# A change to a kernel

A Trainium2 kernel in Tile. Each change is traced through the code before it is run; then its result is given, and at the end why.

## The inputs

From the reference program:

~~~python
D_MODEL = 1024
BATCH = 1
SEQ = 256
DEPTH = 2
HEAD_DIM = D_MODEL // 16
A_HEADS = 4
B_HEADS = 4
C_HEADS = 8
C_KV_HEADS = 2
DIFF_DK = HEAD_DIM // 2
DIFF_DV = HEAD_DIM
CMP_LEN = 32
CMP_STRIDE = 16
CMP_HIDDEN = 2 * HEAD_DIM
SLC_BLOCK = 64
SLC_TOPN = 16
NSA_WINDOW = 512
SWA_WINDOW = 128
QBLK = 128
N_EXPERTS = 8
TOP_K = 2
D_FF_EXPERT = 7 * D_MODEL // 2
D_FF_DENSE = 2816
MOE_BLK = 256
PLE_DIM = 256
LN_EPS = 1e-5
NEG_INF = -1e30
FORCE_SCORE = 1e9
DN_ALPHA = (2 * DEPTH) ** 0.25
DN_BETA = (8 * DEPTH) ** -0.25
N_DENSE = (DEPTH + 1) // 2
N_MOE = DEPTH // 2
PROJ_SIZES = (A_HEADS * HEAD_DIM, 6 * HEAD_DIM, 3 * A_HEADS,
              B_HEADS * 2 * DIFF_DK, B_HEADS * 2 * DIFF_DK, B_HEADS * DIFF_DV,
              C_HEADS * HEAD_DIM, C_KV_HEADS * HEAD_DIM, C_KV_HEADS * HEAD_DIM)
N_PROJ = sum(PROJ_SIZES)
kernel_name = 'hybrid_nsa_diff_swa_moe_deepnorm'
_drawn_inputs = setup_inputs
def setup_inputs(seed: int = 0) -> dict:
    key = jax.random.key(seed)
    keys = iter(jax.random.split(key, 32))
    def nrm(shape, scale):
        return jax.random.normal(next(keys), shape, jnp.float32) * scale
    D = D_MODEL
    return {
        'x': nrm((BATCH, SEQ, D), 1.0),
        'p': nrm((DEPTH, BATCH, SEQ, PLE_DIM), 1.0),
        'w_in': nrm((DEPTH, D, N_PROJ), D ** -0.5),
        'cmp_pos': nrm((DEPTH, 2, CMP_LEN, HEAD_DIM), 0.1),
        'cmp_w1': nrm((DEPTH, 2, CMP_LEN * HEAD_DIM, CMP_HIDDEN), (CMP_LEN * HEAD_DIM) ** -0.5),
        'cmp_w2': nrm((DEPTH, 2, CMP_HIDDEN, HEAD_DIM), CMP_HIDDEN ** -0.5),
        'diff_lambda': nrm((DEPTH, 4, DIFF_DK), 0.1),
        'diff_subln': 1.0 + nrm((DEPTH, DIFF_DV), 0.1),
        'sinks': nrm((DEPTH, C_HEADS), 1.0),
        'w_out': nrm((DEPTH, D, D), D ** -0.5 * DN_BETA),
        'ln1_g': 1.0 + nrm((DEPTH, D), 0.1),
        'ln1_b': nrm((DEPTH, D), 0.02),
        'ffn_w_gate': nrm((N_DENSE, D, D_FF_DENSE), D ** -0.5),
        'ffn_w_up': nrm((N_DENSE, D, D_FF_DENSE), D ** -0.5),
        'ffn_w_down': nrm((N_DENSE, D_FF_DENSE, D), D_FF_DENSE ** -0.5 * DN_BETA),
        'moe_router': nrm((N_MOE, D, N_EXPERTS), D ** -0.5),
        'moe_w_gate': nrm((N_MOE, N_EXPERTS, D, D_FF_EXPERT), D ** -0.5),
        'moe_w_up': nrm((N_MOE, N_EXPERTS, D, D_FF_EXPERT), D ** -0.5),
        'moe_w_down': nrm((N_MOE, N_EXPERTS, D_FF_EXPERT, D), D_FF_EXPERT ** -0.5 * DN_BETA),
        'ln2_g': 1.0 + nrm((DEPTH, D), 0.1),
        'ln2_b': nrm((DEPTH, D), 0.02),
        'ple_gate': nrm((DEPTH, D, D), D ** -0.5),
        'ple_proj': nrm((DEPTH, PLE_DIM, D), PLE_DIM ** -0.5 * DN_BETA),
        'ln3_g': 1.0 + nrm((DEPTH, D), 0.1),
        'ln3_b': nrm((DEPTH, D), 0.02),
    }
def setup_inputs(seed=0):
    import zlib
    import numpy as np
    out = dict(_drawn_inputs(seed))
    spreads = {}
    factors = {'cmp_pos': 4.46, 'diff_lambda': 4.611}
    for name, (base, spread) in spreads.items():
        noise = np.random.default_rng([zlib.crc32(name.encode()), seed]).standard_normal(out[name].shape)
        drawn = base * np.exp(spread * noise) if base else spread * noise
        out[name] = __import__('jax').numpy.asarray(drawn.astype(out[name].dtype))
    for name, factor in factors.items():
        out[name] = (out[name] * factor).astype(out[name].dtype)
    return out
~~~

## The kernel

This version passes the check below. Parts that the changes do not touch are left out, as marked.

~~~python
import math
from contextlib import ExitStack
import concourse.bass as bass
import concourse.tile as tile
from concourse import mybir
from concourse._compat import with_exitstack
F32 = mybir.dt.float32
F32R = mybir.dt.float32r
BF16 = mybir.dt.bfloat16
I32 = mybir.dt.int32
AF = mybir.ActivationFunctionType
OP = mybir.AluOpType
AX = mybir.AxisListType
DEPTH, T, D, P = 2, 256, 1024, 128
NB = T // P
KD = D // P
HD = 64
# ... lines 18 to 22 left out
BIG = 1e30
_S = [2.0 ** (-8.0 * i / 16) for i in range(1, 17)]
SLOPES_C, SLOPES_A, SLOPES_B = _S[:8], _S[8::2], _S[9::2]
GELU = 2.0 * math.sqrt(2.0 / math.pi)
def dram(t, offset, ap):
    return bass.AP(tensor=t.tensor, offset=t.offset + offset, ap=ap)
@with_exitstack
def tile_decoder_trunk(
    ctx: ExitStack, tc: tile.TileContext,
    x, p, w_in, cmp_pos, cmp_w1, cmp_w2, diff_lambda, diff_subln, sinks, w_out, ln1_g, ln1_b,
    ffn_w_gate, ffn_w_up, ffn_w_down, moe_router, moe_w_gate, moe_w_up, moe_w_down, ln2_g, ln2_b,
    ple_gate, ple_proj, ln3_g, ln3_b, out,
):
    nc = tc.nc
    const = ctx.enter_context(tc.tile_pool(name="const", bufs=1))
    ring = ctx.enter_context(tc.tile_pool(name="ring", bufs=6))
    spl = ctx.enter_context(tc.tile_pool(name="spl", bufs=1))
    act = ctx.enter_context(tc.tile_pool(name="act", bufs=1))
    small = ctx.enter_context(tc.tile_pool(name="small", bufs=6))
    psum = ctx.enter_context(tc.tile_pool(name="psum", bufs=1, space=bass.MemoryType.PSUM))
    phase = {}
    def open_phase(name):
        st = ExitStack()
        phase["pool"] = st.enter_context(tc.tile_pool(name=name, bufs=1))
        return st
# ... lines 48 to 54 stand in the diff
        return psum.tile(shape, dt, name="a", tag="a", bufs=4)
    def raw(parts, width):
        t = ring.tile([P, 2048], F32, name="raw", tag="raw")
        for dst, src in parts:
            nc.sync.dma_start(dst(t[:, :width]), src)
        return t[:, :width]
    def split_tiles():
        return (spl.tile([P, 2048], F32R, name="hi", tag="hi", bufs=3),
                spl.tile([P, 2048], F32R, name="lo", tag="lo", bufs=2))
    def split(hi, lo, src):
        nc.scalar.copy(hi, src)
        nc.vector.tensor_sub(lo, src, hi.bitcast(F32))
    def load_split(parts, width):
        t = raw(parts, width)
        hi, lo = split_tiles()
        split(hi[:, :width], lo[:, :width], t)
        return hi, lo
    def mm3(o, lh, ll, rh, rl, start, stop):
        nc.tensor.matmul(o, lh, rh, start=start, stop=False)
        nc.tensor.matmul(o, ll, rh, start=False, stop=False)
        nc.tensor.matmul(o, lh, rl, start=False, stop=stop)
    def w2k(shape=(P, 512), dt=F32):
        return ph(shape, "w2", dt, bufs=6)
    xt = []
    for b in range(NB):
        t = x_tile()
        nc.sync.dma_start(t, x[0, b * P:(b + 1) * P, :])
        xt.append(t)
    ip = const.tile([P, P], F32, name="ip", tag="ip")
    nc.gpsimd.iota(ip, pattern=[[1, P]], base=0, channel_multiplier=-1, allow_small_or_imprecise_dtypes=True)
    ident = const.tile([P, P], F32, name="ident", tag="ident")
    nc.vector.tensor_scalar(ident, ip, 0.0, None, op0=OP.is_equal)
    identb = const.tile([P, P], BF16, name="identb", tag="identb")
    nc.vector.tensor_copy(identb, ident)
    swap = const.tile([P, P], F32, name="swap", tag="swap")
    nc.vector.tensor_copy(swap[:, :HD], ident[:, HD:])
    nc.vector.tensor_copy(swap[:, HD:], ident[:, :HD])
    before = const.tile([P, P], BF16, name="before", tag="before")
    nc.vector.tensor_scalar(before, ip, 0.0, None, op0=OP.is_gt)
# ... lines 94 to 97 left out
    NA, NBB, NCC = 0, 4, 8
    dcmp = const.tile([P, NB, N_CMP], F32, name="dcmp", tag="dcmp")
    nc.gpsimd.iota(dcmp, pattern=[[P, NB], [-16, N_CMP]], base=-31, channel_multiplier=1,
                   allow_small_or_imprecise_dtypes=True)
    mcmp = const.tile([P, NB, N_CMP], F32, name="mcmp", tag="mcmp")
    nc.vector.tensor_scalar(mcmp, dcmp, 0.0, BIG, op0=OP.is_lt, op1=OP.mult)
    nbcmp = const.tile([P, NB, 4, N_CMP], F32, name="nbcmp", tag="nbcmp")
    for h in range(4):
        nc.vector.scalar_tensor_tensor(nbcmp[:, :, h, :], dcmp, SLOPES_A[h], mcmp, op0=OP.mult, op1=OP.add)
    any_cmp = const.tile([P, NB], F32, name="any_cmp", tag="any_cmp")
    nc.vector.tensor_scalar(any_cmp, dcmp[:, :, 0], 0.0, None, op0=OP.is_ge)
    hblk = const.tile([P, 4], F32, name="hblk", tag="hblk")
    nc.gpsimd.iota(hblk, pattern=[[-N_CMP, 4]], base=0, channel_multiplier=1, allow_small_or_imprecise_dtypes=True)
    hblk2 = const.tile([P, 4], F32, name="hblk2", tag="hblk2")
    nc.vector.tensor_scalar(hblk2, hblk, float(N_CMP), None, op0=OP.is_lt)
    nc.vector.scalar_tensor_tensor(hblk, hblk, 0.0, hblk2, op0=OP.is_ge, op1=OP.mult)
    slot_i = const.tile([P, P], F32, name="slot_i", tag="slot_i")
    nc.gpsimd.iota(slot_i, pattern=[[1, P]], base=0, channel_multiplier=0, allow_small_or_imprecise_dtypes=True)
    tie = const.tile([P, N_EXP, N_EXP], F32, name="tie", tag="tie")
    nc.gpsimd.iota(tie, pattern=[[1, N_EXP], [-1, N_EXP]], base=0, channel_multiplier=0,
                   allow_small_or_imprecise_dtypes=True)
# ... lines 119 to 122 left out
    sk = const.tile([P, DEPTH, 8], F32, name="sk", tag="sk")
    sub = const.tile([P, DEPTH, HD], F32, name="sub", tag="sub")
    pos = const.tile([HD, P], F32, name="pos", tag="pos")
    cw2 = const.tile([P, DEPTH, 2, P], F32, name="cw2", tag="cw2")
    rout = const.tile([P, KD, N_EXP], F32, name="rout", tag="rout")
    def load_small():
        nc.sync.dma_start(dl.rearrange("p a b c d -> p (a b c d)"), dram(diff_lambda, 0, [[0, P], [1, DEPTH * 128]]))
        nc.sync.dma_start(sk.rearrange("p a b -> p (a b)"), dram(sinks, 0, [[0, P], [1, DEPTH * 8]]))
        nc.sync.dma_start(sub.rearrange("p a b -> p (a b)"), dram(diff_subln, 0, [[0, P], [1, DEPTH * HD]]))
        nc.sync.dma_start(pos, dram(cmp_pos, 0, [[P, HD], [1, P]]))
        for s in range(2):
            nc.sync.dma_start(cw2[:, :, :, s * HD:(s + 1) * HD], cmp_w2.rearrange("l j k n -> k l j n"))
        nc.sync.dma_start(rout, moe_router[0].rearrange("(k p) e -> p k e", p=P))
    nlam = const.tile([P, DEPTH], F32, name="nlam", tag="nlam")
    nsk = const.tile([P, DEPTH, 8], F32, name="nsk", tag="nsk")
    posT = const.tile([P, HD], F32, name="posT", tag="posT")
    def prep_small():
        pr = small.tile([P, DEPTH, 2, 32], F32, name="pr", tag="pr", bufs=1)
        nc.vector.tensor_mul(pr, dl[:, :, :, 0, :], dl[:, :, :, 1, :])
        sm = small.tile([P, DEPTH, 2], F32, name="sm", tag="sm", bufs=1)
        nc.vector.tensor_reduce(sm, pr, axis=AX.X, op=OP.add)
        em = small.tile([P, DEPTH, 2], F32, name="em", tag="em", bufs=1)
        nc.scalar.activation(em, sm, AF.Exp)
        nc.vector.tensor_sub(nlam, em[:, :, 1], em[:, :, 0])
        for i in range(DEPTH):
            init = 0.8 - 0.6 * math.exp(-0.3 * i)
            nc.vector.tensor_scalar(nlam[:, i:i + 1], nlam[:, i:i + 1], -init, None, op0=OP.add)
            nc.vector.tensor_scalar(sub[:, i, :], sub[:, i, :], 1.0 - init, None, op0=OP.mult)
        nc.vector.tensor_scalar(nsk, sk, -1.0, None, op0=OP.mult)
        t = mbank([P, HD])
        nc.tensor.transpose(t, pos, ident[:HD, :HD])
# ... lines 154 to 161 stand in the diff
                c = (4 * g + k) * P
                nc.tensor.transpose(t[:, k, :], src[:, c:c + P], ident)
            s = slice(4 * g, 4 * g + 4)
            if want_f:
                nc.vector.tensor_copy(xf[:, s], t)
            if hl:
                split(xh[:, s], xl[:, s], t)
        return xf, xh, xl
    def layer_norm(y, mean_sum, g, bb):
        st = small.tile([P, 6], F32, name="st", tag="st")
# ... lines 172 to 182 stand in the diff
        nc.sync.dma_start(t[:, 0, :], dram(g, i * D, [[0, P], [1, D]]))
        nc.sync.dma_start(t[:, 1, :], dram(bb, i * D, [[0, P], [1, D]]))
        return t
    def res_ln(xb, acc, lnp):
        y = x_tile()
        ms = small.tile([P, 2], F32, name="ms", tag="ms")
        for n in range(2):
            s = slice(512 * n, 512 * n + 512)
            nc.vector.scalar_tensor_tensor(y[:, s], xb[:, s], ALPHA, acc[n], op0=OP.mult, op1=OP.add,
                                           accum_out=ms[:, n:n + 1])
# ... lines 193 to 212 stand in the diff
            n = sum(c for _, c in segs)
            parts, o = [], 0
            for c0, c in segs:
# ... lines 216 to 235 stand in the diff
        gate = [at([P, 12], f"gate{b}") for b in range(NB)]
# ... lines 237 to 299 stand in the diff
            nc.vector.tensor_copy(BL[j][:, :, 15], posT[:, (2 * i + j) * 16:(2 * i + j) * 16 + 16])
            for s in range(2):
                pr = slice(s * HD, s * HD + HD)
                v = (KV if s == j else sw)[pr].rearrange("p (n l s) -> p l n s", n=16, l=8, s=2)
# ... lines 304 to 310 stand in the diff
        hs = small.tile([P, 2, 16], F32, name="hs", tag="hs", bufs=2)
        nc.vector.tensor_copy(hs, ht)
        u = small.tile([P, 2, N_CMP], F32, name="u", tag="u", bufs=2)
        for j in range(2):
            nc.vector.tensor_scalar(u[:, j, :], hs[:, j, 0:15], hs[:, j, 15:16], None, op0=OP.add)
        q = small.tile([P, 2, N_CMP], F32, name="q", tag="q", bufs=2)
        nc.vector.tensor_mul(q, u, u)
        nc.vector.tensor_scalar(q, q, 0.044715, 1.0, op0=OP.mult, op1=OP.add)
        nc.vector.tensor_mul(q, q, u)
        nc.scalar.activation(q, q, AF.Exp, scale=-GELU)
# ... lines 321 to 398 stand in the diff
            t = small.tile([P, 4, N_CMP], F32, name="tc", tag="tc", bufs=2)
            mn = small.tile([P, 4], F32, name="mn", tag="mn")
            nc.vector.tensor_add(t, s, nbcmp[:, b])
            nc.vector.tensor_reduce(mn, t, axis=AX.X, op=OP.min)
            nc.vector.tensor_sub(t, t, mn[:, :, None].to_broadcast([P, 4, N_CMP]))
            nc.scalar.activation(t, t, AF.Exp, scale=-1.0)
            ls = small.tile([P, 4], F32, name="ls", tag="ls")
            nc.vector.tensor_reduce(ls, t, axis=AX.X, op=OP.add)
            nc.vector.reciprocal(ls, ls)
            nc.vector.scalar_tensor_tensor(ls, ls, any_cmp[:, b:b + 1], gate[b][:, 0:10:3], op0=OP.mult, op1=OP.mult)
            nc.vector.tensor_mul(t, t, ls[:, :, None].to_broadcast([P, 4, N_CMP]))
            tt = mbank([60, P])
            nc.tensor.transpose(tt, t.rearrange("p a b -> p (a b)"), ident)
# ... lines 412 to 470 stand in the diff
            else:
                r0 = 512 + (g - 2) * 128
                parts = [(v(s * HD, (s + 1) * HD),
                          w_out[i, r0 + 256 * s:r0 + 256 * s + 128, :].rearrange("(k p) n -> p k n", p=HD))
                         for s in range(2)]
            hi, lo = load_split(parts, 2048)
            for b in range(NB):
                for k in range(2):
# ... lines 479 to 487 stand in the diff
            t = mbank([P, 512])
            for k in range(KD):
                hi, lo = halves[k // 4]
                s = slice(512 * (k % 4), 512 * (k % 4) + 512)
                mm3(t, xh[:, k, :], xl[:, k, :], hi[:, s], lo[:, s], k == 0, k == KD - 1)
            ps.append(t)
        return ps
    def w512(w, c0):
        return [load_split([(lambda t: t.rearrange("p (k n) -> p k n", n=512),
                             w[512 * g:512 * g + 512, c0:c0 + 512].rearrange("(k p) n -> p k n", p=P))], 2048)
                for g in range(2)]
    def h_T(h):
        n = h.shape[1] // P
        t = mbank([P, n, P])
        for k in range(n):
            nc.tensor.transpose(t[:, k, :], h[:, k * P:(k + 1) * P], ident)
        hh = ph([P, n, P], "hh", F32R, bufs=2)
        hl = ph([P, n, P], "hl", F32R, bufs=2)
        split(hh, hl, t)
        return hh, hl
    def w_rows(w, r0):
        return load_split([(lambda t: t.rearrange("p (k n) -> p k n", n=D),
                            w[r0:r0 + 256, :].rearrange("(k p) n -> p k n", p=P))], 2048)
    def down(accs, hts, w, r0, nk, first, last):
        for g in range(nk // 2):
            hi, lo = w_rows(w, r0 + 256 * g)
            for acc, (hh, hl) in zip(accs, hts):
                for k in range(2):
                    for n in range(2):
                        s = slice(D * k + 512 * n, D * k + 512 * n + 512)
                        mm3(acc[n], hh[:, 2 * g + k, :], hl[:, 2 * g + k, :], hi[:, s], lo[:, s],
                            first and g == 0 and k == 0, last and g == nk // 2 - 1 and k == 1)
    def swiglu_h(g, u, n=512):
        s = w2k((P, n))
# ... lines 522 to 524 left out
    def ffn(xt, lnp):
        wg, wu, wd = ffn_w_gate[0], ffn_w_up[0], ffn_w_down[0]
        fctx = open_phase("ffn")
        xT = [to_T(xt[b], False) for b in range(NB)]
        accs = [[abank([P, 512]) for _ in range(2)] for _ in range(NB)]
# ... lines 530 to 553 left out
    def moe(xt, lnp):
        wg, wu, wd = moe_w_gate[0], moe_w_up[0], moe_w_down[0]
# ... lines 556 to 568 left out
        for b in range(NB):
# ... lines 570 to 587 left out
            nc.vector.scalar_tensor_tensor(tmp, s1, 1.0, L[:, b], op0=OP.mult, op1=OP.mult, accum_out=lv[:, 0:1])
            nc.vector.scalar_tensor_tensor(tmp, s2, 1.0, L[:, b], op0=OP.mult, op1=OP.mult, accum_out=lv[:, 1:2])
            nc.vector.tensor_sub(lv[:, 2:3], lv[:, 1:2], lv[:, 0:1])
            nc.scalar.activation(lv[:, 2:3], lv[:, 2:3], AF.Exp)
            nc.vector.tensor_scalar(lv[:, 3:4], lv[:, 2:3], 1.0, None, op0=OP.add)
            nc.vector.reciprocal(lv[:, 3:4], lv[:, 3:4])
            nc.vector.tensor_mul(lv[:, 2:3], lv[:, 2:3], lv[:, 3:4])
            nc.vector.tensor_scalar(s2, s2, lv[:, 2:3], None, op0=OP.mult)
            nc.vector.scalar_tensor_tensor(G[:, b], s1, lv[:, 3:4], s2, op0=OP.mult, op1=OP.add)
# ... lines 597 to 603 left out
        for b in range(NB):
            t = mbank([P, N_EXP])
            for bb in range(b):
                nc.tensor.matmul(t, ones_b, selb[:, bb], start=(bb == 0), stop=False)
            nc.tensor.matmul(t, before, selb[:, b], start=(b == 0), stop=True)
            off = mt([P, N_EXP], "off", bufs=2)
            nc.vector.tensor_scalar(off, sel[:, b], -1000.0, 1000.0, op0=OP.mult, op1=OP.add)
            nc.vector.tensor_add(slot[:, b], t, off)
        t = mbank([P, N_EXP])
# ... lines 613 to 618 left out
        xp = mt([P, NB, 3, D], "xp", BF16)
        f = []
        for b in range(NB):
            rem = x_tile()
            nc.scalar.copy(xp[:, b, 0, :], xt[b])
            nc.vector.tensor_sub(rem, xt[b], xp[:, b, 0, :])
            nc.scalar.copy(xp[:, b, 1, :], rem)
            nc.vector.tensor_sub(rem, rem, xp[:, b, 1, :])
            nc.scalar.copy(xp[:, b, 2, :], rem)
            t = mt([P, D], "f", bufs=2)
            nc.vector.memset(t, 0.0)
            f.append(t)
        def gather(e):
# ... lines 632 to 639 stand in the diff
                    c = (4 * g + k) * P
                    for b in range(NB):
                        for j in range(3):
                            nc.tensor.matmul(t[:, k, :], xp[:, b, j, c:c + P], oh[:, b, :],
                                             start=(b == 0 and j == 0), stop=(b == NB - 1 and j == 2))
                split(xh[:, 4 * g:4 * g + 4], xl[:, 4 * g:4 * g + 4], t)
            t = mbank([P, 3])
            for b in range(NB):
                nc.tensor.matmul(t, oh[:, b, :], Gp[:, b, e, :], start=(b == 0), stop=(b == NB - 1))
            gs = mt([P, 1], "gs", bufs=2)
            nc.vector.tensor_reduce(gs, t, axis=AX.X, op=OP.add)
            tb = mbank([P, NB, P], BF16)
# ... lines 652 to 655 left out
            return xh, xl, gs, ohT
        for e in range(N_EXP):
            xh, xl, gs, ohT = gather(e)
            acc = [abank([P, 512]) for _ in range(2)]
            for c in range(D_EXP // 512):
                ps = gate_up([w512(wg[e], 512 * c), w512(wu[e], 512 * c)], xh, xl)
                ht = h_T(swiglu_h(*ps))
                down([acc], [ht], wd[e], 512 * c, 4, c == 0, c == D_EXP // 512 - 1)
            yh = mt([P, D], "xf", F32R, bufs=2)
            yl = mt([P, D], "xf", F32R, bufs=2)
            for n in range(2):
                s = slice(512 * n, 512 * n + 512)
                nc.scalar.activation(yh[:, s], acc[n], AF.Copy, scale=gs)
                nc.vector.scalar_tensor_tensor(yl[:, s], acc[n], gs, yh[:, s].bitcast(F32), op0=OP.mult, op1=OP.subtract)
                for b in range(NB):
                    t = abank([P, 512])
# ... lines 672 to 674 left out
        full = nc.values_load(most_i[0:1, 0:1], min_val=0, max_val=T)
        with tc.If(full > P):
            with tc.For_i(0, N_EXP, 1) as e:
                def rows(w, r0, n, c0, m):
                    k = n // P
                    return raw([(lambda t: t.rearrange("p (k n) -> p k n", n=m),
                                 w[bass.ds(e, 1), r0:r0 + n, c0:c0 + m].rearrange("o (k p) n -> p (o k) n", p=P))],
                               k * m).rearrange("p (k n) -> p k n", n=m)
                oh = w2k([P, NB, P])
                sl = small.tile([P, NB, 1], F32, name="sl", tag="sl", bufs=1)
                ge = small.tile([P, NB, 1], F32, name="ge", tag="ge", bufs=1)
                nc.vector.tensor_scalar(sl, slot[:, :, bass.ds(e, 1)], -float(P), None, op0=OP.add)
# ... lines 687 to 707 left out
                acc = [abank([P, 512]) for _ in range(2)]
# ... lines 709 to 739 left out
        res = [res_ln(xt[b], [f[b][:, 0:512], f[b][:, 512:1024]], lnp) for b in range(NB)]
        mctx.close()
        return res
    def ple_pre(i):
# ... lines 744 to 754 left out
        hi, lo = w_rows(ple_proj[i], 0)
        res = []
# ... lines 757 to 766 left out
    def ple(i, xt, pp, lnp):
        xT = [to_T(xt[b], False) for b in range(NB)]
        acc = [[abank([P, 512]) for _ in range(2)] for _ in range(NB)]
        for g in range(4):
            hi, lo = w_rows(ple_gate[i], 256 * g)
# ... lines 772 to 777 left out
        res = []
        for b in range(NB):
            es = []
# ... lines 781 to 788 left out
    for i in range(DEPTH):
        xt = mixers(i, xt)
        lnp = load_ln(ln2_g, ln2_b, i)
        xt = ffn(xt, lnp) if i % 2 == 0 else moe(xt, lnp)
        pctx = open_phase(f"ple{i}")
        pp = ple_pre(i)
        xt = ple(i, xt, pp, load_ln(ln3_g, ln3_b, i))
# ... lines 796 to 802 left out
def kernel(**inputs):
# ... lines 804 to 809 left out
    arrays, args = {}, []
    for name in _INS:
        a = _np.ascontiguousarray(inputs[name])
        arrays[f"in_{name}_dram"] = a
        args.append(nc.dram_tensor(f"in_{name}_dram", a.shape, _mybir.dt.from_np(a.dtype), kind="ExternalInput").ap())
    for i, (shape, dtype) in enumerate(_OUTS):
        dt = _mybir.dt.from_np(_np.dtype(dtype))
        args.append(nc.dram_tensor(f"out_{i}_dram", shape, dt, kind="ExternalOutput").ap())
# ... lines 818 to 822 left out
~~~

## The check

Each version is built for the chip and then run in the instruction-level simulator with its race detector on. The run must end, and the outputs must be finite and agree with the reference within bounds. A version can fail by a data race, a semaphore race, a deadlock, NaN or inf, wrong values, a read of memory that it has not written, or a refusal by the build. The simulator fills memory that was never written with NaN and refuses most reads of bytes that still belong to an earlier tile. Tile gives a tile its slot at its first write; tiles of one tag take their slots in the order in which the code first writes them, while other ready work may be reordered; a deadlock over slots is found when the kernel is built. The race detector takes semaphore waits and drains, with what follows from them, as order. Queue order serves between TensorE's matmuls and transposes, except in the row-tile case below; on another engine it does not order a compute instruction's write after an earlier compute instruction's read, whatever the distance. It also counts as data races, when nothing orders them, two engines on one PSUM bank and 32-partition quadrant, reads included; two matmuls from different row tiles of one tiling mode into one bank and quadrant; and two Pool instructions in which different Q7 cores both read or both write the same 16 partitions, the cores being counted from each operand's start partition. A wait on an engine's compute instruction covers its earlier compute instructions. Most reads of SBUF or PSUM bytes last written under another tensor's name are refused, padding included.

## Change 1, to the kernel above

~~~diff
--- before.py
+++ after.py
@@ -48,7 +48,7 @@
     def ph(shape, tag, dt=F32, bufs=1):
         return phase["pool"].tile(list(shape), dt, name=tag, tag=tag, bufs=bufs)
     def x_tile():
-        return act.tile([P, D], F32, name="x", tag="x", bufs=5)
+        return act.tile([P, D], F32, name="x", tag="x", bufs=4)
     def mbank(shape, dt=F32):
         return psum.tile(shape, dt, name="m", tag="m", bufs=4)
     def abank(shape, dt=F32):
@@ -154,8 +154,8 @@
         nc.vector.tensor_copy(posT, t)
     def to_T(src, want_f, hl=True):
         xf = ph([P, KD, P], "xf", bufs=2) if want_f else None
-        xh = act.tile([P, KD, P], F32R, name="xh", tag="xh", bufs=2) if hl else None
-        xl = act.tile([P, KD, P], F32R, name="xl", tag="xl", bufs=2) if hl else None
+        xh = act.tile([P, KD, P], F32R, name="xh", tag="xh", bufs=3) if hl else None
+        xl = act.tile([P, KD, P], F32R, name="xl", tag="xl", bufs=3) if hl else None
         for g in range(2):
             t = mbank([P, 4, P])
             for k in range(4):
@@ -172,11 +172,12 @@
         nc.vector.tensor_scalar(st[:, 0:1], mean_sum[:, 0:1], mean_sum[:, 1:2], -1.0 / D, op0=OP.add, op1=OP.mult)
         z = x_tile()
         nc.scalar.activation(z, y, AF.Square, bias=st[:, 0:1], accum_out=st[:, 1:2])
+        nc.vector.scalar_tensor_tensor(y, y, st[:, 0:1], g, op0=OP.add, op1=OP.mult)
         nc.vector.tensor_scalar(st[:, 2:3], st[:, 1:2], 1.0 / D, EPS, op0=OP.mult, op1=OP.add)
         nc.gpsimd.tensor_tensor(st[:, 3:4], st[:, 2:3], neg_half[:, 0:1], op=OP.pow)
-        nc.vector.tensor_scalar(z, y, st[:, 0:1], st[:, 3:4], op0=OP.add, op1=OP.mult)
-        nc.vector.tensor_mul(z, z, g)
-        nc.vector.tensor_add(z, z, bb)
+        for n in range(2):
+            s = slice(512 * n, 512 * n + 512)
+            nc.vector.scalar_tensor_tensor(z[:, s], y[:, s], st[:, 3:4], bb[:, s], op0=OP.mult, op1=OP.add)
         return z
     def load_ln(g, bb, i):
         t = act.tile([P, 2, D], F32, name="lnp", tag="lnp", bufs=1)
@@ -193,20 +194,7 @@
         return layer_norm(y, ms, lnp[:, 0, :], lnp[:, 1, :])
     def mixers(i, xt):
         attn = open_phase(f"attn{i}")
-        def at(shape, tag, bufs=1, dt=F32):
-            return ph(shape, tag, dt, bufs)
-        dist = w2k((P, T))
-        nc.gpsimd.iota(dist, pattern=[[-1, T]], base=P, channel_multiplier=1, allow_small_or_imprecise_dtypes=True)
-        m_causal = w2k((P, T))
-        nc.vector.tensor_scalar(m_causal, dist, 0.0, BIG, op0=OP.is_lt, op1=OP.mult)
-        m_win = w2k((P, T))
-        nc.vector.tensor_scalar(m_win, dist, float(P), BIG, op0=OP.is_ge, op1=OP.mult)
-        nc.vector.tensor_add(m_win, m_win, m_causal)
-        nbias = ph([P, 16, T], "nbias")
-        for h in range(16):
-            s, m = ((SLOPES_A[h], m_causal) if h < 4 else (SLOPES_B[h - 4], m_causal) if h < 8
-                    else (SLOPES_C[h - 8], m_win))
-            nc.vector.scalar_tensor_tensor(nbias[:, h, :], dist, s, m, op0=OP.mult, op1=OP.add)
+        at = ph
         def win(c0, n):
             return w_in[i, :, c0:c0 + n].rearrange("(k p) n -> p k n", p=P)
         def wtile(segs):
@@ -216,20 +204,33 @@
                 parts.append((lambda t, o=o, c=c, n=n: t.rearrange("p (k n) -> p k n", n=n)[:, :, o:o + c], win(c0, c)))
                 o += c
             return raw(parts, KD * n).rearrange("p (k n) -> p k n", n=n)
+        wQa = wtile([(0, 256)])
+        wKa = wtile([(384, 64), (384, 64), (512, 64), (512, 64)])
         xT = [to_T(xt[b], True) for b in range(NB)]
-        wA = wtile([(0, 256)])
-        wB = wtile([(256, 128), (384, 64), (384, 64)])
-        wC = wtile([(512, 64), (512, 64), (1932, 128)])
+        wVr = wtile([(448, 64), (576, 64), (2060, 128)])
+        wVb = wtile([(1164, 256)])
         wg = at([P, KD, 12], "wg")
         nc.sync.dma_start(wg, win(640, 12))
         if i == 0:
             load_small()
             prep_small()
+        dist = at((P, T), "t", bufs=4)
+        nc.gpsimd.iota(dist, pattern=[[-1, T]], base=P, channel_multiplier=1, allow_small_or_imprecise_dtypes=True)
+        m_causal = at((P, T), "t", bufs=4)
+        nc.vector.tensor_scalar(m_causal, dist, 0.0, BIG, op0=OP.is_lt, op1=OP.mult)
+        m_win = at((P, T), "t", bufs=4)
+        nc.vector.tensor_scalar(m_win, dist, float(P), BIG, op0=OP.is_ge, op1=OP.mult)
+        nc.vector.tensor_add(m_win, m_win, m_causal)
+        nbias = at([P, 16, T], "nbias")
+        for h in range(16):
+            s, m = ((SLOPES_A[h], m_causal) if h < 4 else (SLOPES_B[h - 4], m_causal) if h < 8
+                    else (SLOPES_C[h - 8], m_win))
+            nc.vector.scalar_tensor_tensor(nbias[:, h, :], dist, s, m, op0=OP.mult, op1=OP.add)
         KSW = at([P, 2, T], "KSW")
         QA = [at([P, 2, P], f"QA{b}") for b in range(NB)]
-        QB = [at([P, 2, P], f"QB{b}") for b in range(NB)]
+        QB = [at([P, 2, P], f"QA{b}") for b in range(NB)]
         QC = [at([P, 4, P], f"QC{b}") for b in range(NB)]
-        KB = at([P, 2, T], "KB")
+        KB = at([P, 2, T], "KSW")
         KC = at([P, T], "KC")
         KV = at([P, T], "KV")
         V = [at([P, 512], f"V{b}") for b in range(NB)]
@@ -237,63 +238,81 @@
         def proj(b, o, lhs):
             for k in range(KD):
                 nc.tensor.matmul(o, lhs(k), xT[b][0][:, k, :], start=(k == 0), stop=(k == KD - 1))
-        for b in range(NB):
-            t = mbank([P, 4, P])
-            proj(b, t[:, 0, :], lambda k: wA[:, k, 0:128])
-            proj(b, t[:, 1, :], lambda k: wA[:, k, 128:256])
-            proj(b, t[:, 2, :], lambda k: wB[:, k, 128:256])
-            proj(b, t[:, 3, :], lambda k: wC[:, k, 0:128])
+        def softmax_unit(b, maps, scores, finish, sink=None):
+            n, W = len(maps), P * (b + 1)
+            s = mbank([P, n, W])
+            t = at((P, n, W), "t", bufs=4)
+            mn = small.tile([P, 4], F32, name="mn", tag="mn")
+            ls = small.tile([P, 4], F32, name="ls", tag="ls")
+            args = [scores(m) for m in maps]
+            for a, (lhsT, rhs, _) in enumerate(args):
+                nc.tensor.matmul(s[:, a, :], lhsT, rhs, start=True, stop=True)
+            for a, (_, _, nb) in enumerate(args):
+                nc.vector.tensor_tensor_reduce(out=t[:, a, :], in0=s[:, a, :], in1=nbias[:, nb, T - W:], scale=1.0,
+                                               scalar=3e38, op0=OP.add, op1=OP.min, accum_out=mn[:, a:a + 1])
+            if sink is not None:
+                es = small.tile([P, 4], F32, name="es", tag="es")
+                nc.vector.tensor_tensor(mn[:, :n], mn[:, :n], nsk[:, i, sink:sink + n], op=OP.min)
+                nc.vector.tensor_add(es[:, :n], mn[:, :n], sk[:, i, sink:sink + n])
+                nc.scalar.activation(es[:, :n], es[:, :n], AF.Exp)
+            for a in range(n):
+                nc.scalar.activation(t[:, a, :], t[:, a, :], AF.Exp, bias=mn[:, a:a + 1], scale=-1.0,
+                                     accum_out=ls[:, a:a + 1])
+            if sink is not None:
+                nc.vector.tensor_add(ls[:, :n], ls[:, :n], es[:, :n])
+            nc.vector.reciprocal(ls[:, :n], ls[:, :n])
+            finish(t, ls)
+            return t
+        def scaled(t, ls, a):
+            nc.vector.tensor_scalar(t[:, a, :], t[:, a, :], ls[:, a:a + 1], None, op0=OP.mult)
+        def transposed(b, t, maps):
+            o = mbank([P, len(maps), b + 1, P])
+            for g, a in enumerate(maps):
+                for kb in range(b + 1):
+                    nc.tensor.transpose(o[:, g, kb, :], t[:, a, kb * P:(kb + 1) * P], ident)
+            r = at((P, len(maps), b + 1, P), "r", bufs=3)
+            nc.scalar.copy(r, o)
+            return r
+        mix = [(act.tile([P, KD, P], F32R, name="mh", tag="xh", bufs=3), act.tile([P, KD, P], F32R, name="ml", tag="xl", bufs=3))
+               for _ in range(NB)]
+        for b in range(NB):
+            t = abank([P, 4, P])
+            for j in range(2):
+                proj(b, t[:, j, :], lambda k: wQa[:, k, j * P:(j + 1) * P])
+            for j in range(2):
+                proj(b, t[:, 2 + j, :], lambda k: wKa[:, k, j * P:(j + 1) * P])
             nc.scalar.activation(QA[b], t[:, 0:2, :], AF.Copy, scale=-HD ** -0.5)
             nc.vector.tensor_copy(KSW[:, :, b * P:(b + 1) * P], t[:, 2:4, :])
-        for b in range(NB):
-            t = mbank([P, 2, P])
-            proj(b, t[:, 0, :], lambda k: wB[:, k, 0:128])
-            nc.vector.tensor_copy(KV[:, b * P:(b + 1) * P], t[:, 0, :])
-            for k in range(KD):
-                nc.tensor.matmul(t[:, 1, 0:12], xT[b][0][:, k, :], wg[:, k, :], start=(k == 0), stop=(k == KD - 1))
-            nc.scalar.activation(gate[b], t[:, 1, 0:12], AF.Exp, scale=-1.0)
-            nc.vector.tensor_scalar(gate[b], gate[b], 1.0, None, op0=OP.add)
-            nc.vector.reciprocal(gate[b], gate[b])
-        wVb = wtile([(1164, 256)])
-        wVr = wtile([(448, 64), (576, 64), (2060, 128)])
         vs = []
         for g in range(2):
             hi, lo = split_tiles()
             h4, l4 = (t.rearrange("p (k n) -> p k n", n=512) for t in (hi, lo))
             s = slice(4 * g, 4 * g + 4)
-            for o, n, src in ((0, 128, wVr[:, s, 0:128]), (128, 256, wVb[:, s, :]), (384, 128, wVr[:, s, 128:256])):
+            for o, n, src in ((0, 128, wVr[:, s, 0:128]), (384, 128, wVr[:, s, 128:256]), (128, 256, wVb[:, s, :])):
                 split(h4[:, :, o:o + n], l4[:, :, o:o + n], src)
             vs.append((h4, l4))
-        for b in range(NB):
-            t = mbank([P, 512])
+        wKV = wtile([(256, 128), (1932, 128)])
+        w1 = [raw([(lambda t: t.rearrange("p (l n) -> p l n", n=P),
+                    cmp_w1[i, j].rearrange("(l p) n -> p l n", p=P))], 2048).rearrange("p (l n) -> p l n", n=P)
+              for j in range(2)]
+        for b in range(NB):
+            t = abank([P, 512])
             for k in range(KD):
                 h4, l4 = vs[k // 4]
                 mm3(t, xT[b][1][:, k, :], xT[b][2][:, k, :], h4[:, k % 4, :], l4[:, k % 4, :], k == 0, k == KD - 1)
             nc.scalar.copy(V[b], t)
-        wQb = wtile([(652, 256)])
-        wKb = wtile([(908, 256)])
-        for b in range(NB):
-            t = mbank([P, 4, P])
-            for j in range(2):
-                proj(b, t[:, j, :], lambda k: wQb[:, k, j * P:(j + 1) * P])
-                proj(b, t[:, 2 + j, :], lambda k: wKb[:, k, j * P:(j + 1) * P])
-            nc.scalar.activation(QB[b], t[:, 0:2, :], AF.Copy, scale=-32 ** -0.5)
-            nc.vector.tensor_copy(KB[:, :, b * P:(b + 1) * P], t[:, 2:4, :])
-        wQc = []
-        for j in range(2):
-            wQc.append(wtile([(1420 + 256 * g + 64 * r, 64) for r in (2 * j, 2 * j + 1) for g in range(2)]))
-        for b in range(NB):
-            t = mbank([P, 4, P])
-            for r in range(4):
-                proj(b, t[:, r, :], lambda k: wQc[r // 2][:, k, (r % 2) * P:(r % 2) * P + P])
-            nc.scalar.activation(QC[b], t, AF.Copy, scale=-HD ** -0.5)
-            t = mbank([P, P])
-            proj(b, t, lambda k: wC[:, k, 128:256])
-            nc.vector.tensor_copy(KC[:, b * P:(b + 1) * P], t)
-        w1 = [raw([(lambda t: t.rearrange("p (l n) -> p l n", n=P),
-                    cmp_w1[i, j].rearrange("(l p) n -> p l n", p=P))], 2048).rearrange("p (l n) -> p l n", n=P)
-              for j in range(2)]
-        sw = mbank([P, T])
+        for b in range(NB):
+            t = abank([P, 3, P])
+            proj(b, t[:, 0, :], lambda k: wKV[:, k, 0:128])
+            proj(b, t[:, 1, :], lambda k: wKV[:, k, 128:256])
+            for k in range(KD):
+                nc.tensor.matmul(t[:, 2, 0:12], xT[b][0][:, k, :], wg[:, k, :], start=(k == 0), stop=(k == KD - 1))
+            nc.vector.tensor_copy(KV[:, b * P:(b + 1) * P], t[:, 0, :])
+            nc.vector.tensor_copy(KC[:, b * P:(b + 1) * P], t[:, 1, :])
+            nc.scalar.activation(gate[b], t[:, 2, 0:12], AF.Exp, scale=-1.0)
+            nc.vector.tensor_scalar(gate[b], gate[b], 1.0, None, op0=OP.add)
+            nc.vector.reciprocal(gate[b], gate[b])
+        sw = abank([P, T])
         nc.tensor.matmul(sw, swap, KV, start=True, stop=True)
         BL = [at([P, 16, 16], f"BL{j}") for j in range(2)]
         for j in range(2):
@@ -304,7 +323,7 @@
                 for hf in range(2):
                     eng = nc.scalar.copy if s != j else nc.vector.tensor_copy
                     eng(BL[j][pr, 8 * hf:8 * hf + 8, 0:15], v[:, :, hf:hf + 15, s])
-        ht = mbank([P, 2, 16])
+        ht = abank([P, 2, 16])
         for j in range(2):
             for l in range(16):
                 nc.tensor.matmul(ht[:, j, :], w1[j][:, l, :], BL[j][:, l, :], start=(l == 0), stop=(l == 15))
@@ -321,78 +340,21 @@
         nc.vector.tensor_scalar(q, q, 1.0, None, op0=OP.add)
         nc.vector.reciprocal(q, q)
         nc.vector.tensor_mul(u, u, q)
-        t = mbank([P, 512])
+        t = abank([P, 512])
         nc.tensor.matmul(t[:, 0:N_CMP], cw2[:, i, 0, :], u[:, 0, :], start=True, stop=True)
         for s in range(2):
             nc.vector.tensor_copy(kcb[s * HD:(s + 1) * HD, s, :], t[s * HD:(s + 1) * HD, 0:N_CMP])
         u4 = small.tile([P, 4, N_CMP], F32, name="u4", tag="u4", bufs=2)
         nc.vector.tensor_copy(u4, u[:, 1, None, :].to_broadcast([P, 4, N_CMP]))
-        t = mbank([P, 512])
-        nc.tensor.matmul(t[:60, 0:HD], u4, cw2[:, i, 1, 0:HD], start=True, stop=True)
+        nc.tensor.matmul(t[:60, 256:256 + HD], u4, cw2[:, i, 1, 0:HD], start=True, stop=True)
         vcb = at([60, 4, HD], "vcb")
         for h in range(4):
-            nc.vector.tensor_scalar(vcb[:, h, :], t[:60, 0:HD], hblk[:60, h:h + 1], None, op0=OP.mult)
-        mix = []
-        def softmax_unit(b, maps, scores, factor, sink=None):
-            n, W = len(maps), P * (b + 1)
-            s = mbank([P, n, W])
-            t = w2k((P, n, W))
-            mn = small.tile([P, 4], F32, name="mn", tag="mn")
-            ls = small.tile([P, 4], F32, name="ls", tag="ls")
-            for a, m in enumerate(maps):
-                lhsT, rhs, nb = scores(m)
-                nc.tensor.matmul(s[:, a, :], lhsT, rhs, start=True, stop=True)
-                nc.vector.tensor_tensor_reduce(out=t[:, a, :], in0=s[:, a, :], in1=nbias[:, nb, T - W:], scale=1.0,
-                                               scalar=3e38, op0=OP.add, op1=OP.min, accum_out=mn[:, a:a + 1])
-            if sink is not None:
-                es = small.tile([P, 4], F32, name="es", tag="es")
-                nc.vector.tensor_tensor(mn[:, :n], mn[:, :n], nsk[:, i, sink:sink + n], op=OP.min)
-                nc.vector.tensor_add(es[:, :n], mn[:, :n], sk[:, i, sink:sink + n])
-                nc.scalar.activation(es[:, :n], es[:, :n], AF.Exp)
-            for a in range(n):
-                nc.scalar.activation(t[:, a, :], t[:, a, :], AF.Exp, bias=mn[:, a:a + 1], scale=-1.0,
-                                     accum_out=ls[:, a:a + 1])
-            if sink is not None:
-                nc.vector.tensor_add(ls[:, :n], ls[:, :n], es[:, :n])
-            nc.vector.reciprocal(ls[:, :n], ls[:, :n])
-            factor(ls)
-            dg = w2k((P, n, P))
-            for a in range(n):
-                nc.vector.tensor_scalar(dg[:, a, :], ident, ls[:, a:a + 1], None, op0=OP.mult)
-            return t, dg
-        def transposed(b, t, dg, groups):
-            n = len(groups)
-            o = mbank([P, n, b + 1, P])
-            for g, ms in enumerate(groups):
-                for kb in range(b + 1):
-                    for a in ms:
-                        nc.tensor.matmul(o[:, g, kb, :], t[:, a, kb * P:(kb + 1) * P], dg[:, a, :],
-                                         start=(a == ms[0]), stop=(a == ms[-1]))
-            r = w2k((P, n, b + 1, P))
-            nc.scalar.copy(r, o)
-            return r
+            nc.vector.tensor_scalar(vcb[:, h, :], t[:60, 256:256 + HD], hblk[:60, h:h + 1], None, op0=OP.mult)
+        wQc = [wtile([(1420 + 256 * g + 64 * r, 64) for r in (2 * j, 2 * j + 1) for g in range(2)]) for j in range(2)]
         for b in range(NB):
             W, n = P * (b + 1), 4 // (b + 1)
-            mh = act.tile([P, KD, P], F32R, name="xh", tag="xh", bufs=2)
-            ml = act.tile([P, KD, P], F32R, name="xl", tag="xl", bufs=2)
-            mix.append((mh, ml))
+            mh, ml = mix[b]
             OA = abank([P, 2, P])
-            done = []
-            for j in range(2):
-                both = [(br, 2 * j + g) for br in range(2) for g in range(2)]
-                for u0 in range(0, 4, n):
-                    maps = both[u0:u0 + n]
-                    def sc(m):
-                        br, h = m
-                        pr = slice((h % 2) * HD, (h % 2) * HD + HD)
-                        return QA[b][pr, h // 2, :], KSW[pr, br, :W], NA + h
-                    def fac(ls):
-                        for o in range(0, n, 2):
-                            br, h = maps[o]
-                            nc.vector.tensor_mul(ls[:, o:o + 2], ls[:, o:o + 2], gate[b][:, 3 * h + 1 + br:3 * h + 5 + br:3])
-                    t, dg = softmax_unit(b, maps, sc, fac)
-                    r = transposed(b, t, dg, [[a] for a in range(n)])
-                    done += [(m, r[:, a]) for a, m in enumerate(maps)]
             s = mbank([P, 4, N_CMP])
             for j in range(2):
                 nc.tensor.matmul(s[:, 2 * j:2 * j + 2, :], QA[b][:, j, :], kcb, start=True, stop=True)
@@ -412,59 +374,99 @@
             ct = small.tile([60, P], F32, name="ct", tag="ct", bufs=2)
             nc.vector.tensor_copy(ct, tt)
             for j in range(2):
-                for (br, h), r in done:
-                    if h // 2 == j:
+                both = [(br, 2 * j + g) for br in range(2) for g in range(2)]
+                for u0 in range(0, 4, n):
+                    maps = both[u0:u0 + n]
+                    def sc(m):
+                        br, h = m
+                        pr = slice((h % 2) * HD, (h % 2) * HD + HD)
+                        return QA[b][pr, h // 2, :], KSW[pr, br, :W], h
+                    def fin(t, ls):
+                        for o in range(0, n, 2):
+                            br, h = maps[o]
+                            nc.vector.tensor_mul(ls[:, o:o + 2], ls[:, o:o + 2], gate[b][:, 3 * h + 1 + br:3 * h + 5 + br:3])
+                        for a in range(n):
+                            scaled(t, ls, a)
+                    r = transposed(b, softmax_unit(b, maps, sc, fin), range(n))
+                    if u0 == 0:
+                        nc.tensor.matmul(OA[:, j, :], vcb[:, 2 * j:2 * j + 2, :].rearrange("p a b -> p (a b)"), ct,
+                                         start=True, stop=False)
+                    for a, (br, h) in enumerate(maps):
                         for kb in range(b + 1):
                             nc.tensor.matmul(OA[(h % 2) * HD:(h % 2) * HD + HD, j, :], V[kb][:, br * HD:br * HD + HD],
-                                             r[:, kb, :], start=(br == 0 and kb == 0), stop=False)
-                nc.tensor.matmul(OA[:, j, :], vcb[:, 2 * j:2 * j + 2, :].rearrange("p a b -> p (a b)"), ct,
-                                 start=False, stop=True)
+                                             r[:, a, kb, :], start=False, stop=(br == 1 and kb == b))
             split(mh[:, 0:2, :], ml[:, 0:2, :], OA)
-            OB = abank([P, 4, HD])
+        for b in range(NB):
+            t = abank([P, 4, P])
+            for r in range(4):
+                proj(b, t[:, r, :], lambda k: wQc[r // 2][:, k, (r % 2) * P:(r % 2) * P + P])
+            nc.scalar.activation(QC[b], t, AF.Copy, scale=-HD ** -0.5)
+        wQb = wtile([(652, 256)])
+        wKb = wtile([(908, 256)])
+        for b in range(NB):
+            W, n = P * (b + 1), 4 // (b + 1)
+            mh, ml = mix[b]
+            OC = abank([P, 4, P])
+            for g in range(2):
+                for r0 in range(0, 4, n):
+                    def sc(r):
+                        pr = slice(g * HD, g * HD + HD)
+                        return QC[b][pr, r, :], KC[pr, :W], 8 + 4 * g + r
+                    def fin(t, ls):
+                        for a in range(n):
+                            scaled(t, ls, a)
+                    r_ = transposed(b, softmax_unit(b, list(range(r0, r0 + n)), sc, fin, sink=4 * g + r0), range(n))
+                    for a in range(n):
+                        for kb in range(b + 1):
+                            nc.tensor.matmul(OC[g * HD:(g + 1) * HD, r0 + a, :],
+                                             V[kb][:, 384 + HD * g:448 + HD * g], r_[:, a, kb, :],
+                                             start=(kb == 0), stop=(kb == b))
+            split(mh[:, 4:8, :], ml[:, 4:8, :], OC)
+        for b in range(NB):
+            t = abank([P, 4, P])
+            for j in range(2):
+                proj(b, t[:, j, :], lambda k: wQb[:, k, j * P:(j + 1) * P])
+            for j in range(2):
+                proj(b, t[:, 2 + j, :], lambda k: wKb[:, k, j * P:(j + 1) * P])
+            nc.scalar.activation(QB[b], t[:, 0:2, :], AF.Copy, scale=-32 ** -0.5)
+            nc.vector.tensor_copy(KB[:, :, b * P:(b + 1) * P], t[:, 2:4, :])
+        lnp = load_ln(ln1_g, ln1_b, i)
+        for b in range(NB):
+            W, n = P * (b + 1), 4 // (b + 1)
+            mh, ml = mix[b]
+            OB = mbank([P, 4, HD])
             for m0 in range(0, 8, n):
-                maps = list(range(m0, m0 + n))
                 def sc(m):
                     o = (m % 4) * 32
-                    return QB[b][o:o + 32, m // 4, :], KB[o:o + 32, m // 4, :W], NBB + m // 2
-                def fac(ls):
+                    return QB[b][o:o + 32, m // 4, :], KB[o:o + 32, m // 4, :W], 4 + m // 2
+                def fin(t, ls):
                     nc.vector.tensor_scalar(ls[:, 1:n:2], ls[:, 1:n:2], nlam[:, i:i + 1], None, op0=OP.mult)
-                t, dg = softmax_unit(b, maps, sc, fac)
-                r = transposed(b, t, dg, [[a, a + 1] for a in range(0, n, 2)])
+                    for a in range(0, n, 2):
+                        scaled(t, ls, a)
+                        nc.vector.scalar_tensor_tensor(t[:, a, :], t[:, a + 1, :], ls[:, a + 1:a + 2], t[:, a, :],
+                                                       op0=OP.mult, op1=OP.add)
+                r = transposed(b, softmax_unit(b, list(range(m0, m0 + n)), sc, fin), range(0, n, 2))
                 for a in range(n // 2):
                     h = m0 // 2 + a
                     for kb in range(b + 1):
                         nc.tensor.matmul(OB[:, h, :], r[:, a, kb, :], V[kb][:, 128 + HD * h:192 + HD * h],
                                          start=(kb == 0), stop=(kb == b))
-            sq = w2k((P, 4, HD))
+            sq = at((P, 4, HD), "t", bufs=4)
             nc.scalar.activation(sq, OB, AF.Square)
             rs = small.tile([P, 4], F32, name="rs", tag="rs", bufs=2)
             nc.vector.tensor_reduce(rs, sq, axis=AX.X, op=OP.add)
             nc.vector.tensor_scalar(rs, rs, 1.0 / HD, EPS, op0=OP.mult, op1=OP.add)
             nc.gpsimd.tensor_tensor(rs, rs, neg_half, op=OP.pow)
-            ob = w2k((P, 4, HD))
+            ob = at((P, 4, HD), "t", bufs=4)
             nc.vector.tensor_mul(ob, OB, rs[:, :, None].to_broadcast([P, 4, HD]))
             nc.vector.tensor_mul(ob, ob, sub[:, i, None, :].to_broadcast([P, 4, HD]))
             t = mbank([P, 2, P])
             for j in range(2):
                 nc.tensor.transpose(t[:, j, :], ob[:, 2 * j:2 * j + 2, :].rearrange("p a b -> p (a b)"), ident)
             split(mh[:, 2:4, :], ml[:, 2:4, :], t)
-            OC = abank([P, 4, P])
-            for g in range(2):
-                for r0 in range(0, 4, n):
-                    def sc(r):
-                        pr = slice(g * HD, g * HD + HD)
-                        return QC[b][pr, r, :], KC[pr, :W], NCC + 4 * g + r
-                    t, dg = softmax_unit(b, list(range(r0, r0 + n)), sc, lambda ls: None, sink=4 * g + r0)
-                    r_ = transposed(b, t, dg, [[a] for a in range(n)])
-                    for a in range(n):
-                        for kb in range(b + 1):
-                            nc.tensor.matmul(OC[g * HD:(g + 1) * HD, r0 + a, :],
-                                             V[kb][:, 384 + HD * g:448 + HD * g], r_[:, a, kb, :],
-                                             start=(kb == 0), stop=(kb == b))
-            split(mh[:, 4:8, :], ml[:, 4:8, :], OC)
-        lnp = load_ln(ln1_g, ln1_b, i)
         acc = [[abank([P, 512]) for _ in range(2)] for _ in range(NB)]
-        for g in range(4):
+        order = (0, 2, 3, 1)
+        for g in order:
             v = (lambda lo_, hi_: (lambda t: t.rearrange("p (k n) -> p k n", n=D)[lo_:hi_]))
             if g < 2:
                 parts = [(v(0, P), w_out[i, 256 * g:256 * g + 256, :].rearrange("(k p) n -> p k n", p=P))]
@@ -479,9 +481,11 @@
                     c = 2 * g + k
                     for n in range(2):
                         s = slice(D * k + 512 * n, D * k + 512 * n + 512)
-                        mm3(acc[b][n], mix[b][0][:, c, :], mix[b][1][:, c, :], hi[:, s], lo[:, s], c == 0, c == KD - 1)
+                        mm3(acc[b][n], mix[b][0][:, c, :], mix[b][1][:, c, :], hi[:, s], lo[:, s],
+                            g == order[0] and k == 0, g == order[-1] and k == 1)
+        res = [res_ln(xt[b], acc[b], lnp) for b in range(NB)]
         attn.close()
-        return [res_ln(xt[b], acc[b], lnp) for b in range(NB)]
+        return res
     def gate_up(parts, xh, xl):
         ps = []
         for halves in parts:
@@ -632,8 +636,8 @@
             oh = mt([P, NB, P], "oh", BF16, bufs=2)
             for b in range(NB):
                 nc.vector.tensor_scalar(oh[:, b, :], slot_i, slot[:, b, e:e + 1], None, op0=OP.is_equal)
-            xh = act.tile([P, KD, P], F32R, name="xh", tag="xh", bufs=2)
-            xl = act.tile([P, KD, P], F32R, name="xl", tag="xl", bufs=2)
+            xh = act.tile([P, KD, P], F32R, name="xh", tag="xh", bufs=3)
+            xl = act.tile([P, KD, P], F32R, name="xl", tag="xl", bufs=3)
             for g in range(2):
                 t = mbank([P, 4, P])
                 for k in range(4):
~~~

### Trace

1. Hunks in the diff's order.
- `x_tile`: tag "x" goes from 5 to 4 slots.
- `to_T`, `mix`, `gather`: tags "xh" and "xl" go from 2 to 3 slots.
- `layer_norm`: `y` is rewritten in place as (y−mean)·g, then `z` = y·rstd + bb in two halves.
- `mixers` head: `dist` and the masks move to the new tag "t" (4 slots); weight loads are regrouped in tag "raw" (6 slots).
- `QB` takes tag "QA{b}" and `KB` takes tag "KSW", one slot each.
- `softmax_unit` issues all score matmuls first. `transposed` uses real transposes into "m", then tag "r" (3 slots).
- The projections, `sw` and `ht` move from "m" to "a". The `kcb` and `vcb` matmuls share one bank.
- Mixer A starts `OA` with the `vcb` matmul. The mixer order becomes A, C, B. `OB` moves to "m".
- The `w_out` order becomes (0, 2, 3, 1). `res_ln` moves before `attn.close()`.

2. The removed and new bodies of `softmax_unit` differ in what stands between two score matmuls. Old: matmul into `s[:, a, :]`, then `tensor_tensor_reduce` reading `s[:, a, :]`, then the next matmul. All maps share one tile: `s = mbank([P, n, W])` is 4×128×4 = 2048 bytes at b=0 and 2×256×4 = 2048 bytes at b=1, one bank. Tile serialises two engines on one bank, so each old matmul waited on the VectorE read before it, which had waited on the previous matmul. That chain ordered the matmuls by semaphore.

3. The new loop is `for a, (lhsT, rhs, _) in enumerate(args): nc.tensor.matmul(s[:, a, :], lhsT, rhs, start=True, stop=True)`. No other engine touches `s` between these matmuls, so only queue order remains. Do neighbours come from different row tiles? The Trainium skill, "TensorE: Matmul & The Clock Gate", states that the row position follows the start partition of `lhsT` and `rhs`, and that matmuls on distinct row groups run concurrently.

4. Mixer A by hand, b=0, n=4, j=0: `both` = (0,0), (0,1), (1,0), (1,1). `pr = slice((h % 2) * HD, (h % 2) * HD + HD)` gives partitions 0:64, 64:128, 0:64, 64:128. Each matmul has K=64 and M=128, since `QA[b][pr, h // 2, :]` is [64,128]. Row positions are 0, 64, 0, 64, all in the same tiling mode. Each output covers partitions 0 to 127, so all four quadrants of the one bank. At b=1, n=2: maps (0,0), (0,1) give rows 0 and 64 again. The last trip, j=1, u0=2, has (1,2), (1,3), also rows 0 and 64.

5. Does any wait separate a=0 from a=1? Both wait on `QA[0]` from ScalarE, on `KSW` from VectorE and on the slot of `s`. None of these follows from the completion of matmul a=0. The Trainium skill, "PSUM — Partial Sum Buffer", says that different row tiles may not access one bank at once and that software has to synchronise them. The check counts two matmuls from different row tiles of one mode into one bank and quadrant as a data race, and queue order does not serve there. This pair is met in layer 0, at the first `softmax_unit` call.

6. Mixer B has the same pattern: `o = (m % 4) * 32` gives rows 0, 32, 64, 96 at b=0, K=32, into one bank. Mixer C uses `pr = slice(g * HD, g * HD + HD)` with g fixed within a call, so one row tile serves the whole unit and queue order is enough.

7. A refusal or deadlock at build time would come earlier, so slots are counted next. Tag "raw", 6 slots: wQa, wKa, wVr, wVb, wKV, w1[0] fill them. w1[1] needs one of them released, such as wQa, whose release follows the QA projection. That projection needs only `xT` and an "a" slot, so it is free. wQc[0], wQc[1], wQb and wKb take slots released by earlier tiles, such as wKa, wVr, wVb and wKV, all read earlier in program order.

8. Tags "xh"/"xl", 3 slots: xT[0], xT[1], mix[0], mix[1] are four tiles. The last readers of `xT[b][1]` and `xT[b][2]` are the V `mm3` calls, and the first write of `mix[0]` is `split(mh[:, 0:2, :], ml[:, 0:2, :], OA)`, after V. At most three of the four tiles are live at once. The later projections read `xT[b][0]`, tag "xf", which holds its own two slots.

9. Tag "x", 4 slots: `res_ln` for b=0 holds xt[0], xt[1], y, z, which is four. After it xt[0] and y are released, and b=1 holds xt[1], z0, y, z. In `moe`, `rem` adds a third and a fourth tile to xt. The lines of `ple_pre` are left out, so their use of "x" is not counted.

10. Tag "t", 4 slots: `dist`, `m_causal` and `m_win` are released after `nbias`. Tag "m" in mixer B holds `OB` plus `s` and `o`, three of four. Tag "a": `OA`, `OC` and the projection tiles are each released by their evacuation before the four `acc` tiles are needed. `QB[b]` and `KB` are first written after mixer A has read `QA[b]` and `KSW`, and nothing in A depends on them. No cycle appears. SBUF growth is 8 KiB for xh/xl less 4 KiB for x, while "w2" (12 KiB) gives way to "t" (8 KiB) and "r" (6 KiB) and the shared tags save 4 KiB.

11. `OA` accumulation: the `vcb` matmul has lhsT [60,128], `start=True`, and writes `OA[:, j, :]` on all partitions, setting its bits. The following matmuls have `start=False` and add. For j=1 the new start clears the bank's bits after the j=0 group has finished, leaving its data. The K=60 matmul starts at row 0, as do the K=128 ones. Values hold.

12. The `kcb`/`vcb` bank: the second matmul writes `t[:60, 256:256 + HD]` with `start=True`. It clears bits only, and Tile orders it against the VectorE copies of `t[..., 0:N_CMP]`. Each reader takes only written columns.

13. `layer_norm`: the in-place write of `y` follows the ScalarE read by a tracked dependency. ((y−mean)·g)·rstd + bb equals the old formula. In the `w_out` order, `start` falls on g=0, k=0 and `stop` on g=1, k=1, and c = 2g+k still covers 0 to 7. Column offsets of wKa (384, 512), wKV (256, 1932) and the V pieces match the old tiles, and nbias indices 0, 4, 8 equal `NA`, `NBB`, `NCC`. In B, t[a]·ls[a] + t[a+1]·ls[a+1] reproduces the old two-matmul sum.

14. Weighing: slots, space and values give no fault in the printed lines. The one fault found is present on every schedule, since no semaphore links the score matmuls. The first is in layer 0, mixer A, b=0, rows 0 and 64 into the bank of `s`, and mixer B repeats it later. The version should build and then fail as a PSUM bank data race between row tiles.

Verdict before the run: it fails with a data race (chance of passing: 14 in 100).

### Result

The version failed with a data race.

~~~text
PsumBankConflict: PSUM bank conflict (core 0): PE WRITE(m_550) and the earlier PE WRITE(m_550) both use PSUM bank 1, partitions 0-31, and nothing orders them: the earlier instruction is PE instruction #216 and engine PE is only synchronized with PE instructions through #214. PSUM collision: two Tensor Engine matmuls from different row tiles (stationary operands at SBUF partitions 0 and 64, tiling mode 64x128) write the same PSUM bank quadrant (partitions 0-127 and 0-127) without ordering. The PE array runs different row tiles of one tiling mode concurrently; on trn2 this is NRT error 1004 (PSUM_COLLISION) at 4 or more fp32 columns per matmul and silently wrong sums at 1-2 columns.
Prior Instruction I-554 :  PE Matmult out=[dt.float32@m_550_set:[[512, 128], [1, 128]]] in=[dt.float32@KSW_226_set:[[512, 64], [1, 128]], dt.float32@QA0_227_set:[[256, 64], [1, 128]]] start_tensor_calc=True stop_tensor_calc=True tile_size=(64, 128) tile_position=(0, 0) 
Current Instruction I-555 :  PE Matmult out=[dt.float32@m_550_set+128:[[512, 128], [1, 128]]] in=[dt.float32@KSW_226_set+32768:[[512, 64], [1, 128]], dt.float32@QA0_227_set+16384:[[256, 64], [1, 128]]] start_tensor_calc=True stop_tensor_calc=True tile_size=(64, 128) tile_position=(64, 0) 
~~~

## Trying a fix

Steps 3 to 5 found this fault: I-554 and I-555 write `m_550` from row tiles 0 and 64, mode 64x128, with PE synchronized only through #214, before #216. A repair must order neighbouring score matmuls; the shared `softmax_unit` also covers mixer B's rows from step 6.

~~~diff
--- before.py
+++ after.py
@@ -245,8 +245,7 @@
             mn = small.tile([P, 4], F32, name="mn", tag="mn")
             ls = small.tile([P, 4], F32, name="ls", tag="ls")
-            args = [scores(m) for m in maps]
-            for a, (lhsT, rhs, _) in enumerate(args):
+            for a, m in enumerate(maps):
+                lhsT, rhs, nb = scores(m)
                 nc.tensor.matmul(s[:, a, :], lhsT, rhs, start=True, stop=True)
-            for a, (_, _, nb) in enumerate(args):
                 nc.vector.tensor_tensor_reduce(out=t[:, a, :], in0=s[:, a, :], in1=nbias[:, nb, T - W:], scale=1.0,
                                                scalar=3e38, op0=OP.add, op1=OP.min, accum_out=mn[:, a:a + 1])
~~~

Each `tensor_tensor_reduce` now waits for its matmul, and the next matmul waits for that VectorE access to the same bank, so differing row tiles are ordered by semaphores in mixers A and B. The patch adds no tile and no space. The failing version had already built; a left-out line or the new accumulation and shared tags could still hide a second fault, but the printed lines show none, so a pass is likely. Chance of passing: 88 in 100.

The patched version passed the check.

The pass confirms that the row-tile conflict is gone and that no second fault showed; the patched version was not run on a chip. The patch cures the fault by putting a semaphore-backed VectorE access between neighbouring score matmuls. It gives up the change's matmuls-first order, in mixer C too, where queue order was enough. "A repair must order neighbouring score matmuls" is too strict: separate banks would also do, or 128-row operands in which one side is zero outside the head's rows.

## Why change 1 failed

The rule stands in the message and in the Trainium skill, "PSUM — Partial Sum Buffer", which agree: different row tiles of one tiling mode may not write one bank quadrant unordered. Before the change the same slices were safe, because `tensor_tensor_reduce` read `s` between two matmuls and Tile's same-bank serialisation chained them by semaphore.

The fault is real on a chip too: the same page reports error 1004 from 4 fp32 columns up, and each of these matmuls writes 128 or more.

The trace in hindsight. Steps 3 to 5 decided it: the message names the pair of step 4. That the failing version's build went through settles its slot counts in steps 7 to 10 and the space question, where step 9 had left out `ple_pre` and step 10 formed no total. Step 2 rested on Tile's same-bank serialisation in the old loop; the patched version brings that order back and passes, which bears the step out. The second fault of step 6, in mixer B, was not run to failure; the merged loop orders those matmuls as well. The failing run did not reach the value checks of steps 11 to 13; the pass of the patched version agrees with them.

To carry over. When a change gathers matmuls into one PSUM tile back to back and moves the other engine's reads after them, list the start partition of each `lhsT` and `rhs`. Any two of them, neighbours or not, that lie in different row tiles of one tiling mode and write the same bank and 32-partition quadrant need a wait or an explicit drain between them. Separate banks, outputs in separate quadrants, or 128-row operands padded with zeros also remove the conflict.
